# A change to a kernel

A Trainium2 kernel in Tile. Each change is traced through the code before it is run; then its result is given, and at the end why.

## The inputs

From the reference program:

~~~python
D_MODEL = 1024
BATCH = 1
SEQ = 2048
DEPTH = 1
DEC_BATCH = 8
DEC_SEQ = 1
PAST_LEN = 1024
PAGE_SIZE = 128
HEAD_DIM = 128
HEADS_PER_GROUP = 4
GROUPS = ((128, 1), (512, 4), (2048, 16))
N_GROUPS = len(GROUPS)
N_HEADS = N_GROUPS * HEADS_PER_GROUP
ATTN_QKV = N_HEADS * HEAD_DIM
ATTN_OUT = HEADS_PER_GROUP * HEAD_DIM
CONV_CH = D_MODEL // 2
CONV_WIDTH = 31
ALPHA = (2.0 * DEPTH) ** 0.25
BETA = (8.0 * DEPTH) ** -0.25
LN_EPS = 1e-5
NEG = -1e30
IN_SIZES = (ATTN_QKV, ATTN_QKV, ATTN_QKV, ATTN_OUT, 2 * CONV_CH, CONV_CH, D_MODEL, D_MODEL)
IN_COLS = sum(IN_SIZES)
SPLIT_POINTS = tuple(int(s) for s in np.cumsum(IN_SIZES)[:-1])
kernel_name = "hybrid_dilated_swa_conformer_conv_decode_step"
_first_inputs = setup_inputs
_narrow_inputs = setup_inputs
~~~

The reference program's inputs, by name, type and shape:

~~~text
x_prompt: float32 [1, 2048, 1024]
x_sample: float32 [8, 1, 1024]
c_prompt: float32 [1, 1024]
c_sample: float32 [8, 1024]
cache_kv_w128: float32 [8, 128, 2, 4, 128]
cache_kv_w512: float32 [8, 512, 2, 4, 128]
cache_kv_w2048: float32 [8, 1024, 2, 4, 128]
state_conv: float32 [8, 30, 512]
w_c: float32 [1024, 3072]
b_c: float32 [3072]
w_in: float32 [1024, 8704]
b_in: float32 [8704]
conv_w: float32 [31, 512]
conv_b: float32 [512]
conv_norm_g: float32 [512]
conv_norm_b: float32 [512]
w_pa: float32 [512, 1024]
w_pb: float32 [512, 1024]
w_o: float32 [1024, 1024]
ln_g: float32 [1024]
ln_b: float32 [1024]
~~~

## The kernel

This version passes the check below. Parts that the changes do not touch are left out, as marked.

~~~python
import math
from contextlib import ExitStack
import concourse.bass as bass
import concourse.tile as tile
from concourse import mybir
from concourse._compat import with_exitstack
F32 = mybir.dt.float32
F32R = mybir.dt.float32r
AF = mybir.ActivationFunctionType
OP = mybir.AluOpType
AX = mybir.AxisListType
PSUM = bass.MemoryType.PSUM
DRAM = bass.MemoryType.DRAM
P = 128
D = 1024
L = 2048
NB = 8
T = L + NB
KT = D // P
GROUPS = ((128, 1), (512, 4), (2048, 16))
NKEY = (128, 128, 64)
ALPHA = 2.0 ** 0.25
EPS = 1e-5
QSC = 128.0 ** -0.5
BIG = 1e30
UNITS = ((0, 0, 512), (1, 0, 512), (2, 0, 512), (3, 0, 256), (3, 256, 264))
C_Q, C_K, C_V, C_GA, C_UA, C_UG, C_GB, C_MA, C_MB = 0, 12, 24, 36, 40, 44, 48, 52, 60
K_ID, K_TB, K_SB, K_OH, K_END = 0, 128, 384, 707, 771
def slope(g, j):
    return 2.0 ** (-8.0 * (4 * g + j + 1) / 12.0)
def f32(ap):
    return ap.bitcast(F32)
@with_exitstack
def hybrid_layer(ctx: ExitStack, tc: tile.TileContext, I, O):
    nc = tc.nc
    ctx.enter_context(tc.manual_schedule())
    PE, ACT, DVE, POOL = nc.tensor, nc.scalar, nc.vector, nc.gpsimd
    def ld(out, in_):
        nc.sync.dma_start(out, in_)
    clock = {"pe": 0.0, "dve": 0.0}
    def cost(ap, per=1.17, fix=60):
        n = 1
        for s in ap.shape[1:]:
            n *= s
        clock["dve"] += (fix + per * n) / 1000.0
    def vts(out, a, s1, s2, op0, op1=None):
        cost(out, 0.8)
        if op1 is None:
            DVE.tensor_scalar(out, a, s1, None, op0=op0)
        else:
            DVE.tensor_scalar(out, a, s1, s2, op0=op0, op1=op1)
    def vtt(out, a, b, op):
        cost(out)
        DVE.tensor_tensor(out, a, b, op=op)
    def vstt(out, a, s, b, op0, op1):
        cost(out)
        DVE.scalar_tensor_tensor(out, a, s, b, op0=op0, op1=op1)
    def vred(out, a, op, negate=False):
        cost(a)
        DVE.tensor_reduce(out, a, axis=AX.X, op=op, negate=negate)
    def vcopy(out, a):
        cost(out, 1.0)
        DVE.tensor_copy(out, a)
    post = []
    def later(fn):
        post.append(fn)
    def flush():
        fns, post[:] = post[:], []
        for fn in fns:
            fn()
    cst = ctx.enter_context(tc.tile_pool(name="cst", bufs=1))
    hp = ctx.enter_context(tc.tile_pool(name="hp", bufs=1))
    dp = ctx.enter_context(tc.tile_pool(name="dp", bufs=1, space=DRAM))
    wa = ctx.enter_context(tc.tile_pool(name="wa", bufs=2))
    psA_cm = tc.tile_pool(name="psA", bufs=1, space=PSUM)
    psA = psA_cm.__enter__()
    def ps(tag, shape=(P, 512)):
        bufs = {"pm": 3, "S": 2, "PT": 2, "U": 1}[tag]
        return psA.tile(list(shape), F32, name="ps_" + tag, tag=tag, bufs=bufs)
    kc = cst.tile([P, K_SB], F32, name="kc")
    ld(kc, I["consts"][:, :K_SB])
    ident = kc[:, K_ID:K_ID + P]
    tab = kc[:, K_TB:K_TB + 256]
    mhalf = cst.tile([P, 1], F32, name="mhalf")
    DVE.memset(mhalf, -0.5)
    orow = [dp.tile([L, 3, 130], F32, name=f"orow{j}") for j in range(4)]
    og_d = dp.tile([4, P, T], F32, name="og_d")
    cg_d = dp.tile([4, P, T], F32, name="cg_d")
    tm_d = dp.tile([8, P, T], F32, name="tm_d")
    tn_d = dp.tile([8, P, T], F32, name="tn_d")
    smp_d = dp.tile([3, 3, 32, P], F32, name="smp_d")
    gate_d = dp.tile([9, D], F32, name="gate_d")
    def h_tiles(x):
        return [hp.tile([P, KT, 512 if c < 3 else 520], F32R, name=f"h{c}{x}", tag=f"h{c}{x}") for c in range(4)]
    raws, wts = {}, {}
    def w_load(col):
        r = wa.tile([P, 1056], F32, name="raw", tag="raw")[:, :D].rearrange("p (k n) -> p k n", n=P)
        ld(r, I["w_in"][:, col * P:(col + 1) * P].rearrange("(k p) n -> p k n", p=P))
        raws[col] = r
    def w_split(col):
        r = raws.pop(col)
        wH = wa.tile([P, KT, P], F32R, name="wH", tag="wH")
        wL = wa.tile([P, 1056], F32R, name="wL", tag="wL")[:, :D].rearrange("p (k n) -> p k n", n=P)
        ACT.activation(wH, r, AF.Copy)
        POOL.tensor_tensor(wL, r, f32(wH), op=OP.subtract)
        wts[col] = (wH, wL)
    seq = [("ma", 0, 0)]
# ... lines 108 to 119 left out
    n_mid = len(seq)
    seq += [("gb", 2, 0), ("gb", 3, 0)]
    def col_of(t):
        kind, a, b = t
        if kind in "qkv":
            return {"q": C_Q, "k": C_K, "v": C_V}[kind] + 4 * a + b
        return {"ga": C_GA, "ua": C_UA, "ug": C_UG, "gb": C_GB, "ma": C_MA, "mb": C_MB}[kind] + a
    st_cm = tc.tile_pool(name="st", bufs=1, side="right")
    st = st_cm.__enter__()
    ctok = st.tile([9, D], F32, name="ctok", tag="ctok")
    nc.scalar.dma_start(ctok[0:1, :], I["c_prompt"])
    nc.scalar.dma_start(ctok[1:9, :], I["c_sample"])
    def big(name):
        return st.tile([P, D], F32, name=name, tag="big", bufs=12)
    order = [(h, k) for h in range(2) for k in range(KT)]
    wcs, xs = {}, {}
    def wc_load(half, kt):
        wcs[half, kt] = big("wc")
        ld(wcs[half, kt], I["w_c"][kt * P:(kt + 1) * P, half * D:(half + 1) * D])
    def x_load(tt):
        xs[tt] = big("xs")
        ld(xs[tt], I["x_prompt"][0, tt * P:(tt + 1) * P, :])
    for hk in order[:12]:
        wc_load(*hk)
    bnat = st.tile([92, P], F32, name="bnat")
    nc.scalar.dma_start(bnat[0:68, :], I["b_in"].rearrange("(n p) -> n p", p=P))
    nc.scalar.dma_start(bnat[68:92, :], I["b_c"].rearrange("(n p) -> n p", p=P))
    cwn = st.tile([34, 512], F32, name="cwn")
    nc.scalar.dma_start(cwn[0:31, :], I["conv_w"])
    for r, nm in enumerate(("conv_b", "conv_norm_g", "conv_norm_b")):
        nc.scalar.dma_start(cwn[31 + r:32 + r, :], I[nm].rearrange("(o n) -> o n", o=1))
    cT = cst.tile([P, KT, 9], F32, name="cT")
    cHL = st.tile([P, KT, 18], F32R, name="cHL")
    pc = ps("PT", (P, KT, 9))
    for kt in range(KT):
# ... lines 155 to 158 left out
    bT = cst.tile([P, 92], F32, name="bT")
# ... lines 160 to 162 left out
    hbT = cst.tile([P, 68], F32, name="hbT")
    DVE.tensor_scalar(hbT, bT[:, 0:68], 0.5, None, op0=OP.mult)
    qbT = cst.tile([P, 12], F32, name="qbT")
    DVE.tensor_scalar(qbT, bT[:, 0:12], QSC, None, op0=OP.mult)
    cwT = cst.tile([P, 4, 34], F32, name="cwT")
    pw = ps("U", (P, 4, 34))
    for i in range(4):
        PE.transpose(pw[:, i, :], cwn[:, i * P:(i + 1) * P], ident[:34, :34])
    DVE.tensor_copy(cwT, pw)
    cgb = cst.tile([P, 4, 2], F32, name="cgb")
    DVE.tensor_scalar(cgb, cwT[:, :, 32:34], 0.5, None, op0=OP.mult)
    cgb4 = cst.tile([P, 4, 2], F32, name="cgb4")
    DVE.tensor_scalar(cgb4, cwT[:, :, 32:34], 0.25, None, op0=OP.mult)
    wcH = hp.tile([P, 4, D], F32R, name="wcH", tag="h3H")
    wcL = hp.tile([P, 4, D], F32R, name="wcL", tag="h3L")
    modT = [cst.tile([P, KT, 9], F32, name=f"modT{h}") for h in range(2)]
    for h in range(2):
        pmod = [ps("S", (18, 512)) for _ in range(2)]
        for kt in range(KT):
            i = h * KT + kt
            w = wcs.pop((h, kt))
            H, Lo = wcH[:, i % 4, :], wcL[:, i % 4, :]
            ACT.activation(H, w, AF.Copy)
            (POOL if i % 3 == 2 else DVE).tensor_tensor(Lo, w, f32(H), op=OP.subtract)
            if i + 12 < len(order):
                wc_load(*order[i + 12])
            if i == 4:
                w_load(col_of(seq[0]))
                for tt in range(4):
                    x_load(tt)
            for n in range(2):
                ns = slice(n * 512, (n + 1) * 512)
                PE.matmul(pmod[n], cHL[:, kt, :], H[:, ns], start=kt == 0, stop=False, skip_group_check=True)
                PE.matmul(pmod[n][0:9], cHL[:, kt, 0:9], Lo[:, ns], start=False, stop=kt == KT - 1, skip_group_check=True)
        mrow = st.tile([18, D], F32, name="mrow", tag="ctok")
        DVE.tensor_copy(mrow[:, 0:512], pmod[0])
        ACT.activation(mrow[:, 512:D], pmod[1], AF.Copy)
        pt = ps("PT", (P, KT, 18))
        for kt in range(KT):
            PE.transpose(pt[:, kt, :], mrow[:, kt * P:(kt + 1) * P], ident[:18, :18])
        bias = bT[:, 68 + KT * h:68 + KT * (h + 1)][:, :, None].to_broadcast([P, KT, 9])
        DVE.scalar_tensor_tensor(modT[h], pt[:, :, 0:9], float(h), bias, op0=OP.add, op1=OP.add)
        DVE.tensor_tensor(modT[h], modT[h], pt[:, :, 9:18], op=OP.add)
    shT, s1T = modT
    for tt in range(4, 12):
        x_load(tt)
    w_split(col_of(seq[0]))
    w_load(col_of(seq[1]))
    hH, hL = h_tiles("H"), h_tiles("L")
    def h_step(c, kt):
        px = ps(("S", "PT")[kt % 2])
        for i in range(4):
            PE.transpose(px[:, i * P:(i + 1) * P], xs[4 * c + i][:, kt * P:(kt + 1) * P], ident)
        H, Lo = hH[c][:, kt, 0:512], hL[c][:, kt, 0:512]
        tmp = st.tile([P, 512], F32, name="htmp", tag="htmp", bufs=3)
        DVE.tensor_scalar(tmp, px, s1T[:, kt, 0:1], shT[:, kt, 0:1], op0=OP.mult, op1=OP.add)
        ACT.activation(H, tmp, AF.Copy)
        (POOL if kt % 2 else DVE).tensor_tensor(Lo, tmp, f32(H), op=OP.subtract)
        if kt == KT - 1:
            for i in range(4):
                xs.pop(4 * c + i)
    def h_samples():
        xsm = st.tile([9, D], F32, name="xsm", tag="ctok")[:NB]
        ld(xsm, I["x_sample"].rearrange("b s d -> b (s d)"))
        px = ps("U", (P, KT, NB))
        for kt in range(KT):
            PE.transpose(px[:, kt, :], xsm[:, kt * P:(kt + 1) * P], ident[:NB, :NB])
        tmp = st.tile([P, KT, NB], F32, name="hs")
        DVE.tensor_tensor(tmp, px, s1T[:, :, 1:9], op=OP.mult)
        DVE.tensor_tensor(tmp, tmp, shT[:, :, 1:9], op=OP.add)
        ACT.activation(hH[3][:, :, 512:520], tmp, AF.Copy)
        DVE.tensor_tensor(hL[3][:, :, 512:520], tmp, f32(hH[3][:, :, 512:520]), op=OP.subtract)
    sqkv = {n: cst.tile([P, 3, 32], F32, name="s" + n) for n in "qkv"}
    sga = cst.tile([P, 4, NB], F32, name="sga")
    us = cst.tile([P, 4, NB], F32, name="us")
    oT = cst.tile([P, 4, NB], F32, name="oT")
    def products(p, col, c, n0, n, kt):
        wH, wL = wts[col]
        for x, (a, b) in enumerate(((wH, hH), (wH, hL), (wL, hH))):
            PE.matmul(p[:, :n], a[:, kt, :], b[c][:, kt, n0:n0 + n], start=kt == 0 and x == 0, stop=kt == KT - 1 and x == 2)
    pend = []
    def settle():
        fns, pend[:] = pend[:], []
        for fn in fns:
            fn()
    def unit(col, c, n0, n, ev, late=False):
        p = ps("pm")
        for kt in range(KT):
            products(p, col, c, n0, n, kt)
        clock["pe"] += 24 * n / 2400.0
        settle()
        if late:
            pend.append(lambda: ev(p, c, n0, n))
        else:
            ev(p, c, n0, n)
    def permuted(dst, g, c, n0, n):
        if g == 0:
            return dst[:, c * 512 + n0:c * 512 + n0 + n]
        if g == 1:
            v = dst.rearrange("p (r c i) -> p r c i", r=4, c=4)
            return v[:, :, c, n0 // 4:(n0 + n) // 4].rearrange("p r i -> p i r")
        v = dst.rearrange("p (r i) -> p r i", r=16)
        t0 = c * 512 + n0
        return v[:, :, t0 // 16:(t0 + n) // 16].rearrange("p r i -> p i r")
    def ev_qkv(kind, g, j, dst):
        idx = 4 * g + j
        col = {"q": C_Q, "k": C_K, "v": C_V}[kind] + idx
        bias = qbT[:, idx:idx + 1] if kind == "q" else bT[:, col:col + 1]
        sc = QSC if kind == "q" else 1.0
        def ev(p, c, n0, n):
            npr = min(n, 512 * (c + 1) - 512 * c - n0)
            src = p[:, :npr]
            if g:
                src = src.rearrange("p (i r) -> p i r", r=4 if g == 1 else 16)
            ACT.activation(permuted(dst, g, c, n0, npr), src, AF.Identity, bias=bias, scale=sc)
            if n > npr:
                ACT.activation(sqkv[kind].rearrange("p g (b j) -> p g b j", j=4)[:, g, :, j], p[:, npr:n], AF.Identity,
                               bias=bias, scale=sc)
        return ev
    def ev_merge(dst_d, d, col, pool, tag="ev", bufs=2):
        def ev(p, c, n0, n):
            e = pool.tile([P, 512], F32, name="ev", tag=tag, bufs=bufs)
            ACT.activation(e[:, :n], p[:, :n], AF.Tanh, bias=hbT[:, col:col + 1], scale=0.5)
            later(lambda: ld(dst_d[d, :, c * 512 + n0:c * 512 + n0 + n], e[:, :n]))
        return ev
    def ev_ga(j, pool, otp):
        col = C_GA + j
        def ev(p, c, n0, n):
            npr = min(n, 512 - n0)
            th = pool.tile([P, 512], F32, name="th", tag="th", bufs=1)
            ACT.activation(th[:, :n], p[:, :n], AF.Tanh, bias=hbT[:, col:col + 1], scale=0.5)
            e = pool.tile([P, 512], F32, name="ev", tag="ev", bufs=2)
            ACT.activation(e[:, :n], p[:, :n], AF.Identity, bias=bT[:, col:col + 1])
            if n > npr:
                vstt(sga[:, j, :], th[:, npr:n], 1.0, e[:, npr:n], OP.add, OP.mult)
            po = otp(c, n0, npr)
            vtt(e[:, :npr], e[:, :npr], po, OP.mult)
            vstt(e[:, :npr], th[:, :npr], 1.0, e[:, :npr], OP.add, OP.mult)
            later(lambda: ld(og_d[j, :, c * 512 + n0:c * 512 + n0 + npr], e[:, :npr]))
        return ev
    def batches(g):
        if g == 0:
            return [[(n, n > 0) for n in range(2 * b, 2 * b + 2)] for b in range(8)]
        if g == 1:
            out = [[(4 * r, False) for r in range(4)]]
            for c in range(1, 4):
                for r in (0, 2):
                    out.append([(4 * r + c, True), (4 * (r + 1) + c, True)])
            return out
        return [[(r, False) for r in range(4 * b, 4 * b + 4)] for b in range(4)]
    def orow_ap(g, j, blks):
        b0, nb = blks[0][0], len(blks)
        if g == 0:
            return orow[j][:].rearrange("(n q) g x -> q n g x", q=P)[:, b0:b0 + nb, g, :]
        if g == 1:
            v = orow[j][:].rearrange("(c q r) g x -> c q r g x", c=4, r=4)
            r0, c0 = b0 // 4, b0 % 4
            return v[c0, :, r0:r0 + nb, g, :]
        return orow[j][:].rearrange("(q r) g x -> q r g x", r=16)[:, b0:b0 + nb, g, :]
    def attention(g, j, hi, Q, K, V):
# ... lines 323 to 325 left out
        def segs(blks):
            o, s = [], 0
            for b, prev in blks:
                o.append((b, prev, s))
                s += 2 if prev else 1
            return o
        def s_qk(i):
            S = ps("S", (P, 4, P))
# ... lines 334 to 338 left out
            X = ra.tile([P, 4, P], F32, name="X", tag="X", bufs=2)
            mz = ra.tile([P, 4, 2], F32, name="mz", tag="mz", bufs=4)
# ... lines 341 to 356 left out
        def s_tr(i):
            X, mz = stt[i]
            ns = sum(2 if p else 1 for _, p in bts[i])
            pt = ps("PT", (P, 4, P))
            for s in range(ns):
                PE.transpose(pt[:, s, :], X[:, s, :], ident)
            clock["pe"] += 0.11 * ns
            Y = ra.tile([P, 4, P], F32, name="Y", tag="Y", bufs=2)
            ACT.activation(Y[:, :ns, :], pt[:, :ns, :], AF.Copy)
            stt[i][0] = Y
        def s_pv(i):
            Y, mz = stt.pop(i)
            nb = len(bts[i])
            U = ps("U", (P, 4, P))
# ... lines 371 to 376 left out
            Uo = ra.tile([P, 4, 130], F32, name="Uo", tag="Uo", bufs=2)
# ... lines 378 to 391 left out
    def kv_out(which, g, j, r0, nr):
        if g == 0:
            return O["kv_w128_prompt"][0, :, which, j, :][:, None, :]
        if g == 1:
            return O["kv_w512_prompt"][0, :, which, j, :].rearrange("(i r) d -> i r d", r=4)[:, r0:r0 + nr, :]
        return O["kv_w2048_prompt"][0, :, which, j, :].rearrange("(i r) d -> i r d", r=16)[:, r0:r0 + nr, :]
    def k_rows(g, j, K):
        grp = {0: [[15]], 1: [[3, 7, 11, 15]], 2: [list(range(4 * i, 4 * i + 4)) for i in range(4)]}[g]
        for i, bl in enumerate(grp):
            pt = ps("PT", (P, 4, P))
            for s, b in enumerate(bl):
                PE.transpose(pt[:, s, :], K[:, b * P:(b + 1) * P], ident)
            Y = ra.tile([P, 4, P], F32, name="Y", tag="Y", bufs=2)
            nb = len(bl)
            vcopy(Y[:, :nb, :], pt[:, :nb, :])
            later(lambda Y=Y, i=i, nb=nb: ld(kv_out(0, g, j, 4 * i if g == 2 else 0, nb), Y[:, :nb, :]))
            yield
    def v_rows(g, j, vT, V):
        for i in range(4):
            pt = ps("PT", (P, 4, P))
            for s in range(4):
                PE.transpose(pt[:, s, :], vT[:, (4 * i + s) * P:(4 * i + s + 1) * P], ident)
            vcopy(V[:, 4 * i:4 * i + 4, :], pt)
            if i % 2:
                if i == 3:
                    bl = {0: slice(15, 16), 1: slice(3, 16, 4), 2: slice(0, 16)}[g]
                    later(lambda: ld(kv_out(1, g, j, 0, {0: 1, 1: 4, 2: 16}[g]), V[:, bl, :]))
                yield
    def combiner(j, bufs, pool):
        ov = orow[j][:].rearrange("(n q) g x -> q n (g x)", q=P)
        part = {}
        def load(c):
            o = bufs[c % 2].rearrange("p (n g x) -> p n g x", n=4, g=3)
            ld(o.rearrange("p n g x -> p n (g x)"), ov[:, 4 * c:4 * c + 4, :])
            part[c] = o
        def work(c):
            o = part[c]
            sm = pool.tile([P, 32], F32, name="cs", tag="cs", bufs=2)
            M, R = sm[:, 0:4], sm[:, 4:8]
            F = sm[:, 8:20].rearrange("p (n g) -> p n g", g=3)
            Z = sm[:, 20:32].rearrange("p (n g) -> p n g", g=3)
# ... lines 433 to 445 left out
        def out(c, n0, npr):
            po = ps("S")
            for i in range(npr // P):
                PE.transpose(po[:, i * P:(i + 1) * P], part[c][:, n0 // P + i, 0, 0:P], ident)
            clock["pe"] += 0.44
            return po[:, :npr]
        return load, work, out
    lane = []
    done = set()
    def mark(gen, *names):
        yield from gen
        done.update(names)
    def step_lane():
        while lane:
            try:
                next(lane[0])
                return True
            except StopIteration:
                lane.pop(0)
        return False
    def guard(name):
        while name not in done:
            flush()
            assert step_lane() or name in done, name
    conv_lane = []
    def ga_tile(i, j, bufs, pool, ticks):
        load, work, out = combiner(j, bufs, pool)
        ev = ev_ga(j, pool, out)
        load(0)
        load(1)
        for k, (c, n0, n) in enumerate(UNITS):
# ... lines 477 to 486 left out
    def conv_step():
        while conv_lane:
            try:
                next(conv_lane[0])
                return True
            except StopIteration:
                conv_lane.pop(0)
        if ("conv", 3) in done and "tail" not in done:
            done.add("tail")
            lane.append(mark(conv_samples(), "csamp"))
            lane.append(conv_norm())
        return False
    def tick():
        flush()
        step_lane()
        if "csamp" in done:
            step_lane()
        clock["dve"] = max(clock["dve"], clock["pe"] - 8)
        while clock["dve"] < clock["pe"]:
            if not conv_step():
                break
    def prefetch(i, k):
        if k == 1 and i + 1 < len(seq):
            w_split(col_of(seq[i + 1]))
            if i + 2 < len(seq):
                w_load(col_of(seq[i + 2]))
    col = col_of(seq[0])
    ev = ev_merge(tm_d, 0, col, st, "htmp", 3)
    steps = [(c, kt) for c in range(4) for kt in range(KT)]
    AHEAD = 3
    for s in range(len(steps) + AHEAD):
        if s < len(steps):
            h_step(*steps[s])
            if s == KT - 1:
                for tt in range(12, 16):
                    x_load(tt)
            if s == 2 * KT:
                h_samples()
        if s >= AHEAD:
            c, kt = steps[s - AHEAD]
            parts = [(n0, n) for cc, n0, n in UNITS if cc == c]
            if kt == 0:
                pcur = [ps("pm") for _ in parts]
            for p, (n0, n) in zip(pcur, parts):
                products(p, col, c, n0, n, kt)
            if kt == KT - 1:
                flush()
                for p, (n0, n) in zip(pcur, parts):
                    ev(p, c, n0, n)
                prefetch(0, c)
    flush()
    st_cm.__exit__(None, None, None)
    ra_cm = tc.tile_pool(name="ra", bufs=2, side="right")
    ra = ra_cm.__enter__()
    hd = {n: ra.tile([P, L], F32, name="hd_" + n, tag="hd_" + n, bufs=1) for n in ("k0", "k1", "q", "v")}
    Vn = ra.tile([P, 16, P], F32, name="hd_V", tag="hd_V", bufs=1)
    for i in range(1, n_attn):
        kind, a, b = seq[i]
        col = col_of(seq[i])
# ... lines 546 to 568 left out
        for k, (c, n0, n) in enumerate(UNITS):
# ... lines 570 to 584 left out
    r4 = ctx.enter_context(tc.tile_pool(name="r4", bufs=1, side="right"))
    rb_cm = tc.tile_pool(name="rb", bufs=1, side="right")
    rb = rb_cm.__enter__()
    stg = rb.tile([P, 2 * D], F32, name="stg")
    ys = {}
    def ytile(i, dt=F32):
        return r4.tile([P, 2112], dt, name=f"y{i}", tag=f"y{i}")
    def evt(tag="ev", bufs=2):
        return r4.tile([P, 528], F32, name=tag, tag=tag, bufs=bufs)
    def rows_bcast(ap, n):
        return ap.rearrange("(o n) -> o n", o=1).to_broadcast([n, ap.shape[0]])
    def s_attn():
        y2, y3 = ytile(2), ytile(3)
        nat = [y2[:32, 384 * n:384 * (n + 1)].rearrange("p (g d) -> p g d", g=3) for n in range(3)]
        SC = y2[:, 1152:1248].rearrange("p (g r) -> p g r", g=3)
        PT = y2[:, 1248:1344].rearrange("p (g r) -> p g r", g=3)
        Sr = y2[:32, 1344:1667]
        SB = y2[:32, 1667:1990]
        ms = y2[:32, 1990:1998]
        OH = y2[:, 2000:2064].rearrange("p (b m) -> p b m", b=NB)
        ld(SB, I["consts"][:32, K_SB:K_SB + 323])
        ld(OH.rearrange("p b m -> p (b m)"), I["consts"][:, K_OH:K_OH + 64])
        for n, nm in enumerate("qkv"):
            pt = ps("PT", (32, 3, P))
# ... lines 609 to 614 left out
        for g, nm in enumerate(("kv_w128_sample", "kv_w512_sample", "kv_w2048_sample")):
# ... lines 616 to 619 left out
        def rows(g, w, b0, nb):
            v = caches[g][b0:b0 + nb, 0:NKEY[g] * GROUPS[g][1]:GROUPS[g][1], w, :, :]
            return v.rearrange("b r j d -> r b (j d)")
        def k_load(i):
            g, bp = work[i]
            h = i % 2
            kk = y3[:NKEY[g], h * D:(h + 1) * D]
            ld(kk.rearrange("p (b x) -> p b x", b=2), rows(g, 0, 2 * bp, 2))
            qq = stg[:NKEY[g], h * D:(h + 1) * D]
            ld(qq, rows_bcast(smp_d[0, g, 8 * bp:8 * bp + 8, :].rearrange("r d -> (r d)"), NKEY[g]))
            return kk, qq
# ... lines 631 to 639 left out
        def v_load(b):
            t = (y3, stg)[b % 2][:, 0:1536].rearrange("p (g x) -> p g x", g=3)
            for g in range(3):
                ld(t[:NKEY[g], g:g + 1, :], rows(g, 1, b, 1))
            return t
        vt = [v_load(0)]
        pS = ps("PT", (32, 320))
# ... lines 647 to 653 left out
        ACT.activation(Sr, Sr, AF.Exp, bias=ms[:, 0:1], accum_out=ms[:, 1:2])
# ... lines 655 to 658 left out
        pt = ps("PT", (P, 96))
# ... lines 660 to 689 left out
        pt = ps("PT", (P, 64))
# ... lines 691 to 695 left out
        pg = [ps("S", (9, 512)) for _ in range(2)]
        bcg, gr = y3[:9, 0:D], y3[:9, D:2 * D]
        ld(bcg, rows_bcast(I["b_c"][2 * D:3 * D], 9))
        def g_load(kt):
            t = stg[:, (kt % 2) * D:(kt % 2 + 1) * D]
            ld(t, I["w_c"][kt * P:(kt + 1) * P, 2 * D:3 * D])
            return t
        nxt = [g_load(0), g_load(1)]
        yield
        for kt in range(KT):
# ... lines 706 to 717 left out
    def u_rows(i, u):
        pt = ps("PT", (30, 256))
        PE.transpose(pt[:, 0:P], u[:, L:L + 30], ident)
        PE.transpose(pt[:NB, P:2 * P], us[:, i, :], ident)
        e = stg[:30, 256 * i:256 * (i + 1)]
        vcopy(e[:, 0:P], pt[:, 0:P])
        vcopy(e[:NB, P:2 * P], pt[:NB, P:2 * P])
        later(lambda: ld(O["conv_prompt"][0, :, i * P:(i + 1) * P], e[:, 0:P]))
        later(lambda: ld(O["conv_sample"][:, 29, i * P:(i + 1) * P], e[:NB, P:2 * P]))
        yield
    def conv(i, u):
        if i >= 2:
            guard("samples")
        y = ys[i] = ytile(i)
        cw = cwT[:, i, :]
        vts(y[:, :L], u[:, 0:L], cw[:, 0:1], cw[:, 31:32], OP.mult, OP.add)
        yield
        for t in range(1, 31):
            vstt(y[:, :L], u[:, t:t + L], cw[:, t:t + 1], y[:, :L], OP.mult, OP.add)
            yield
        done.add(("conv", i))
# ... lines 739 to 744 left out
            pt = ps("PT", (P, 240))
# ... lines 746 to 755 left out
    def rstd_of(sm, m):
        POOL.tensor_scalar(sm[:m, 2:3], sm[:m, 1:2], EPS, None, op0=OP.add)
        POOL.tensor_tensor(sm[:m, 2:3], sm[:m, 2:3], mhalf[:m], op=OP.pow)
        vstt(sm[:m, 3:4], sm[:m, 0:1], -1.0, sm[:m, 2:3], OP.mult, OP.mult)
    def conv_norm():
        nrm = rb.tile([P, 2080], F32, name="nrm", tag="u", bufs=2)[:, :2048].rearrange("p (t n) -> p t n", t=4)
        for c in range(5):
            tt = [(c * 512 + P * k, P) for k in range(4)] if c < 4 else [(L, NB)]
            nt, n = (4, 512) if c < 4 else (1, NB)
            for k, (t0, m) in enumerate(tt):
                px = ps("S")
                for i in range(4):
                    PE.transpose(px[:m, i * P:(i + 1) * P], ys[i][:, t0:t0 + m], ident)
                sm = r4.tile([P, 4], F32, name="lnm", tag="lnm", bufs=4)
                st6 = r4.tile([P, 6], F32, name="ln6", tag="ln6", bufs=2)
# ... lines 771 to 781 left out
                pt = ps("PT")
# ... lines 783 to 793 left out
    def ev_glu(kind, i, col, u):
        def ev(p, c, n0, n):
            npr = min(n, 512 - n0)
            uv = u[:, 30 + c * 512 + n0:30 + c * 512 + n0 + npr]
            if kind == "ua":
                ACT.activation(uv, p[:, :npr], AF.Identity, bias=hbT[:, col:col + 1], scale=0.5)
                if n > npr:
                    ACT.activation(us[:, i, :], p[:, npr:n], AF.Identity, bias=hbT[:, col:col + 1], scale=0.5)
                return
            th = evt()
            ACT.activation(th[:, :n], p[:, :n], AF.Tanh, bias=hbT[:, col:col + 1], scale=0.5)
            vstt(uv, th[:, :npr], 1.0, uv, OP.add, OP.mult)
            if n > npr:
                vstt(us[:, i, :], th[:, npr:n], 1.0, us[:, i, :], OP.add, OP.mult)
        return ev
    def ev_gb(i, col):
        def ev(p, c, n0, n):
            th = evt("th", 1)
            t0 = c * 512 + n0
            ACT.activation(th[:, :n], p[:, :n], AF.Tanh, bias=hbT[:, col:col + 1], scale=0.5)
            e = evt()
            vstt(e[:, :n], p[:, :n], bT[:, col:col + 1], ys[i][:, t0:t0 + n], OP.add, OP.mult)
            vstt(e[:, :n], th[:, :n], 1.0, e[:, :n], OP.add, OP.mult)
            later(lambda: ld(cg_d[i, :, t0:t0 + n], e[:, :n]))
        return ev
    lane.append(mark(s_attn(), "samples"))
    utile = {}
    for i in range(n_attn, n_mid):
        kind, a, _ = seq[i]
        col = col_of(seq[i])
        if kind == "ua":
# ... lines 825 to 828 left out
            u = utile[a] = rb.tile([P, 2080], F32, name="u", tag="u", bufs=2)
# ... lines 830 to 833 left out
        elif kind in ("ma", "mb"):
            ev = ev_merge(tm_d if kind == "ma" else tn_d, a, col, r4)
        elif kind == "ga":
# ... lines 837 to 839 left out
            ub = rb.tile([P, 2080], F32, name="cmb", tag="u", bufs=2)
# ... lines 841 to 844 left out
        for k, (c, n0, n) in enumerate(UNITS):
# ... lines 846 to 866 left out
    rc = ctx.enter_context(tc.tile_pool(name="rc", bufs=1, side="right"))
    oH, oL, bH, bL = (rc.tile([P, 4, 264], F32R, name=n) for n in ("oH", "oL", "bH", "bL"))
    gs = rc.tile([NB, D], F32, name="gs")
    wC = {}
    pieces = []
    for nm, k0, tag in (("w_pa", 0, 0), ("w_pb", 0, 1), ("w_o", 0, 2), ("w_o", 4, 3)):
        for k in range(4):
            pieces.append((nm, k0 + k, tag, k))
    praw = {}
    def p_load(x):
        nm, kt, tag, k = pieces[x]
        r = wa.tile([P, 1056], F32, name="raw", tag="raw")[:, :D]
        ld(r, I[nm][kt * P:(kt + 1) * P, :])
        praw[x] = r
    def p_split(x):
        nm, kt, tag, k = pieces[x]
        if k == 0:
            wC[tag] = (hp.tile([P, 4, D], F32R, name=f"wc{tag}H", tag=f"h{tag}H"),
                       hp.tile([P, 4, D], F32R, name=f"wc{tag}L", tag=f"h{tag}L"))
        H, Lo = (t[:, k, :] for t in wC[tag])
        r = praw.pop(x)
        ACT.activation(H, r, AF.Copy)
        (DVE if k % 2 else POOL).tensor_tensor(Lo, r, f32(H), op=OP.subtract)
        if x + 2 < len(pieces):
            p_load(x + 2)
    def oc_load(cc):
        t0, n = 256 * cc, 256 if cc < 7 else 264
        for src, H, Lo, eng in ((og_d, oH, oL, DVE), (cg_d, bH, bL, POOL)):
            r = rc.tile([P, 4, 264], F32, name="ocr", tag="ocr")
            ld(r[:, :, :n], src[:].rearrange("j p t -> p j t")[:, :, t0:t0 + n])
            ACT.activation(H[:, :, :n], r[:, :, :n], AF.Copy)
            eng.tensor_tensor(Lo[:, :, :n], r[:, :, :n], f32(H[:, :, :n]), op=OP.subtract)
    pair = [("gb", 2), ("gb", 3)]
    w_split(col_of(seq[n_mid + 1]))
    evs = [ev_gb(a, C_GB + a) for _, a in pair]
    p_load(0)
    p_load(1)
    x_next = 0
    for k, (c, n0, n) in enumerate(UNITS):
        for z in range(2):
            unit(C_GB + 2 + z, c, n0, n, evs[z])
            flush()
            u = 2 * k + z
            lim = {1: 2, 2: 4, 3: 6, 4: 8, 5: 10, 6: 12, 9: 14}.get(u, 0)
            while x_next < lim:
                p_split(x_next)
                x_next += 1
            if u == 5:
                oc_load(0)
    flush()
    psA_cm.__exit__(None, None, None)
    psC = ctx.enter_context(tc.tile_pool(name="psC", bufs=4, space=PSUM))
    yH, yL = ytile(0, F32R), ytile(1, F32R)
    yH, yL = (t.rearrange("p (d n) -> p d n", d=8) for t in (yH, yL))
    yc2, yc3 = ytile(2), ytile(3)
    gate, lng, lnb = yc2[:, 0:D], yc2[:, D:2 * D], yc3[:, 0:D]
    def m_load(cc, h):
        t0, n = 256 * cc, 256 if cc < 7 else 264
        out = []
        for src in (tm_d, tn_d):
            t = wa.tile([P, 1056], F32, name="mrg", tag=("wL", "raw")[h]).rearrange("p (d n) -> p d n", d=4)
            ld(t[:, :, :n], src[4 * h:4 * h + 4, :, t0:t0 + n].rearrange("d p t -> p d t"))
            out.append(t)
        return out
    xbuf = [wa.tile([P, D], F32, name="xr", tag="wH") for _ in range(2)] + [yc3[:, D:2 * D]]
    toks = [(t * P, P) for t in range(16)] + [(L, NB)]
    xt = {}
    def xr_load(t):
        t0, m = toks[t]
        b = xbuf[t % 3][:m]
        ld(b, I["x_prompt"][0, t0:t0 + m, :] if m == P else I["x_sample"].rearrange("b s d -> b (s d)"))
        xt[t] = b
    mg = m_load(0, 0)
    def epilogue(t, py):
        t0, m = toks[t]
        x = xt.pop(t)
        gt = gate if m == P else gs
        st = r4.tile([P, 2, 6], F32, name="st", tag="st", bufs=2)
        sm = r4.tile([P, 4], F32, name="lnm", tag="lnm", bufs=4)
        for h in range(2):
            hs = slice(h * 512, (h + 1) * 512)
            tmp = evt("th", 1)
            vtt(tmp[:m, :512], py[h][:m], gt[:m, hs], OP.mult)
            vstt(x[:, hs], x[:, hs], ALPHA, tmp[:m, :512], OP.mult, OP.add)
            DVE.bn_stats(st[:m, h, :], x[:, hs])
        DVE.bn_aggr(sm[:m, 0:2], st[:m])
        rstd_of(sm, m)
        ACT.activation(x, x, AF.Identity, bias=sm[:m, 3:4], scale=sm[:m, 2:3])
        POOL.tensor_tensor(x, x, lng[:m], op=OP.mult)
        POOL.tensor_tensor(x, x, lnb[:m], op=OP.add)
        dst = O["y_prompt"][0, t0:t0 + m, :] if m == P else O["y_sample"].rearrange("b s d -> b (s d)")
        def store():
            ld(dst, x)
            if t + 3 < len(toks):
                xr_load(t + 3)
        later(store)
    for cc in range(8):
        n = 256 if cc < 7 else 264
        mgn = []
        for d in range(8):
            pp = [psC.tile([P, 512], F32, name="pab", tag="pab") for _ in range(2)]
# ... lines 968 to 974 left out
            e1, e2 = evt(), pp[1]
            tm, tn = mg[2 * (d // 4)][:, d % 4, :n], mg[2 * (d // 4) + 1][:, d % 4, :n]
            vstt(e1[:, :n], tm, 1.0, pp[0][:, :n], OP.add, OP.mult)
            vstt(e2[:, :n], tn, 1.0, pp[1][:, :n], OP.add, OP.mult)
            vtt(e1[:, :n], e1[:, :n], e2[:, :n], OP.add)
            ACT.activation(yH[:, d, :n], e1[:, :n], AF.Copy)
            vtt(yL[:, d, :n], e1[:, :n], f32(yH[:, d, :n]), OP.subtract)
            if cc == 0 and d < 2:
                p_split(14 + d)
                if d:
                    mg += m_load(0, 1)
                    for t in range(3):
                        xr_load(t)
                    ld(gate, rows_bcast(gate_d[0], P))
                    ld(lng, rows_bcast(I["ln_g"], P))
                    ld(lnb, rows_bcast(I["ln_b"], P))
                    ld(gs, gate_d[1:9, :])
            if d == 3:
                flush()
            if cc < 7 and d in (4, 7):
                mgn += m_load(cc + 1, d // 5)
        mg = mgn
        if cc < 7:
            oc_load(cc + 1)
        for t in [2 * cc, 2 * cc + 1] + ([16] if cc == 7 else []):
            c0 = toks[t][0] - 256 * cc
            m = toks[t][1]
            py = [psC.tile([P, 512], F32, name="py", tag="py") for _ in range(2)]
            for d in range(8):
                wH, wL = (w[:, d % 4, :] for w in wC[2 + d // 4])
                first, last = d == 0, d == 7
                for a, w, f, l in ((yH, wH, first, False), (yH, wL, False, False), (yL, wH, False, last)):
# ... lines 1007 to 1010 left out
_INS = ["x_prompt", "x_sample", "c_prompt", "c_sample", "cache_kv_w128", "cache_kv_w512", "cache_kv_w2048", "state_conv",
        "w_c", "b_c", "w_in", "b_in", "conv_w", "conv_b", "conv_norm_g", "conv_norm_b", "w_pa", "w_pb", "w_o", "ln_g",
        "ln_b"]
_OUTS = [("y_prompt", (1, L, D)), ("y_sample", (NB, 1, D)), ("kv_w128_prompt", (1, 128, 2, 4, 128)),
# ... lines 1015 to 1032 left out
def kernel(**inputs):
# ... lines 1034 to 1039 left out
    I = {n: nc.dram_tensor(n, a.shape, mybir.dt.from_np(a.dtype), kind="ExternalInput").ap() for n, a in arrays.items()}
    O = {n: nc.dram_tensor(n, s, F32, kind="ExternalOutput").ap() for n, s in _OUTS}
# ... lines 1042 to 1046 left out
~~~

## The check

Each version is built for the chip and then run in the instruction-level simulator with its race detector on. The run must end, and the outputs must be finite and agree with the reference within bounds. A version can fail by a data race, a semaphore race, a deadlock, NaN or inf, wrong values, a read of memory that it has not written, or a refusal by the build. The simulator fills memory that was never written with NaN and refuses most reads of bytes that still belong to an earlier tile. Tile gives a tile its slot at its first write; tiles of one tag take their slots in the order in which the code first writes them, while other ready work may be reordered; a deadlock over slots is found when the kernel is built. The race detector takes semaphore waits and drains, with what follows from them, as order. Queue order serves between TensorE's matmuls and transposes, except in the row-tile case below; on another engine it does not order a compute instruction's write after an earlier compute instruction's read, whatever the distance. It also counts as data races, when nothing orders them, two engines on one PSUM bank and 32-partition quadrant, reads included; two matmuls from different row tiles of one tiling mode into one bank and quadrant; and two Pool instructions in which different Q7 cores both read or both write the same 16 partitions, the cores being counted from each operand's start partition. A wait on an engine's compute instruction covers its earlier compute instructions. Most reads of SBUF or PSUM bytes last written under another tensor's name are refused, padding included.

## Change 1, to the kernel above

~~~diff
--- before.py
+++ after.py
@@ -90,8 +90,8 @@
     tn_d = dp.tile([8, P, T], F32, name="tn_d")
     smp_d = dp.tile([3, 3, 32, P], F32, name="smp_d")
     gate_d = dp.tile([9, D], F32, name="gate_d")
-    def h_tiles(x):
-        return [hp.tile([P, KT, 512 if c < 3 else 520], F32R, name=f"h{c}{x}", tag=f"h{c}{x}") for c in range(4)]
+    def h_tiles(x, n, c0=0):
+        return [hp.tile([P, KT, 512 if c < 3 else 520], F32R, name=f"h{c}{x}", tag=f"h{c}{x}") for c in range(c0, c0 + n)]
     raws, wts = {}, {}
     def w_load(col):
         r = wa.tile([P, 1056], F32, name="raw", tag="raw")[:, :D].rearrange("p (k n) -> p k n", n=P)
@@ -129,17 +129,19 @@
     ctok = st.tile([9, D], F32, name="ctok", tag="ctok")
     nc.scalar.dma_start(ctok[0:1, :], I["c_prompt"])
     nc.scalar.dma_start(ctok[1:9, :], I["c_sample"])
-    def big(name):
-        return st.tile([P, D], F32, name=name, tag="big", bufs=12)
-    order = [(h, k) for h in range(2) for k in range(KT)]
+    order = [(b, h, k) for b in range(4) for h in range(2) for k in range(2)]
     wcs, xs = {}, {}
-    def wc_load(half, kt):
-        wcs[half, kt] = big("wc")
-        ld(wcs[half, kt], I["w_c"][kt * P:(kt + 1) * P, half * D:(half + 1) * D])
+    def wc_load(b, h, k):
+        wcs[b, h, k] = st.tile([P, 4, 256], F32, name="wc", tag="wc", bufs=4)
+        ld(wcs[b, h, k], I["w_c"][k * 512:(k + 1) * 512, h * D + b * 256:h * D + (b + 1) * 256].rearrange("(k p) n -> p k n", p=P))
     def x_load(tt):
-        xs[tt] = big("xs")
+        xs[tt] = st.tile([P, D], F32, name="xs", tag="xs", bufs=8)
         ld(xs[tt], I["x_prompt"][0, tt * P:(tt + 1) * P, :])
-    for hk in order[:12]:
+    for hk in order[:2]:
+        wc_load(*hk)
+    for tt in range(4):
+        x_load(tt)
+    for hk in order[2:4]:
         wc_load(*hk)
     bnat = st.tile([92, P], F32, name="bnat")
     nc.scalar.dma_start(bnat[0:68, :], I["b_in"].rearrange("(n p) -> n p", p=P))
@@ -173,51 +175,50 @@
     DVE.tensor_scalar(cgb, cwT[:, :, 32:34], 0.5, None, op0=OP.mult)
     cgb4 = cst.tile([P, 4, 2], F32, name="cgb4")
     DVE.tensor_scalar(cgb4, cwT[:, :, 32:34], 0.25, None, op0=OP.mult)
-    wcH = hp.tile([P, 4, D], F32R, name="wcH", tag="h3H")
-    wcL = hp.tile([P, 4, D], F32R, name="wcL", tag="h3L")
-    modT = [cst.tile([P, KT, 9], F32, name=f"modT{h}") for h in range(2)]
-    for h in range(2):
-        pmod = [ps("S", (18, 512)) for _ in range(2)]
-        for kt in range(KT):
-            i = h * KT + kt
-            w = wcs.pop((h, kt))
-            H, Lo = wcH[:, i % 4, :], wcL[:, i % 4, :]
+    wcH = hp.tile([P, 4, 4, 256], F32R, name="wcH", tag="h3H")
+    wcL = hp.tile([P, 4, 4, 256], F32R, name="wcL", tag="h3L")
+    modT = cst.tile([P, 2, KT, 9], F32, name="modT")
+    mbias = cst.tile([P, 2, KT], F32, name="mbias")
+    DVE.tensor_copy(mbias[:, 0, :], bT[:, 68:68 + KT])
+    DVE.tensor_scalar(mbias[:, 1, :], bT[:, 68 + KT:68 + 2 * KT], 1.0, None, op0=OP.add)
+    shT, s1T = modT[:, 0], modT[:, 1]
+    def mod_products(b, h, pmod):
+        for k in range(2):
+            i = 4 * b + 2 * h + k
+            w = wcs.pop((b, h, k))
+            H, Lo = wcH[:, i % 4], wcL[:, i % 4]
             ACT.activation(H, w, AF.Copy)
             (POOL if i % 3 == 2 else DVE).tensor_tensor(Lo, w, f32(H), op=OP.subtract)
-            if i + 12 < len(order):
-                wc_load(*order[i + 12])
-            if i == 4:
-                w_load(col_of(seq[0]))
-                for tt in range(4):
-                    x_load(tt)
-            for n in range(2):
-                ns = slice(n * 512, (n + 1) * 512)
-                PE.matmul(pmod[n], cHL[:, kt, :], H[:, ns], start=kt == 0, stop=False, skip_group_check=True)
-                PE.matmul(pmod[n][0:9], cHL[:, kt, 0:9], Lo[:, ns], start=False, stop=kt == KT - 1, skip_group_check=True)
-        mrow = st.tile([18, D], F32, name="mrow", tag="ctok")
-        DVE.tensor_copy(mrow[:, 0:512], pmod[0])
-        ACT.activation(mrow[:, 512:D], pmod[1], AF.Copy)
-        pt = ps("PT", (P, KT, 18))
-        for kt in range(KT):
-            PE.transpose(pt[:, kt, :], mrow[:, kt * P:(kt + 1) * P], ident[:18, :18])
-        bias = bT[:, 68 + KT * h:68 + KT * (h + 1)][:, :, None].to_broadcast([P, KT, 9])
-        DVE.scalar_tensor_tensor(modT[h], pt[:, :, 0:9], float(h), bias, op0=OP.add, op1=OP.add)
-        DVE.tensor_tensor(modT[h], modT[h], pt[:, :, 9:18], op=OP.add)
-    shT, s1T = modT
-    for tt in range(4, 12):
-        x_load(tt)
-    w_split(col_of(seq[0]))
-    w_load(col_of(seq[1]))
-    hH, hL = h_tiles("H"), h_tiles("L")
+            if i + 4 < len(order):
+                wc_load(*order[i + 4])
+            o = pmod[:, h * 256:(h + 1) * 256]
+            for x in range(4):
+                kt = 4 * k + x
+                PE.matmul(o, cHL[:, kt, :], H[:, x, :], start=kt == 0, stop=False, skip_group_check=True)
+                PE.matmul(o[0:9], cHL[:, kt, 0:9], Lo[:, x, :], start=False, stop=kt == KT - 1, skip_group_check=True)
+    def mod_finish(b, pmod):
+        mrow = st.tile([18, 512], F32, name="mrow", tag="ctok")
+        DVE.tensor_copy(mrow, pmod)
+        pt = ps("PT", (P, 2, 2, 18))
+        for x in range(4):
+            PE.transpose(pt[:, x // 2, x % 2, :], mrow[:, x * P:(x + 1) * P], ident[:18, :18])
+        m = modT[:, :, 2 * b:2 * b + 2, :]
+        DVE.tensor_tensor(m, pt[:, :, :, 0:9], mbias[:, :, 2 * b:2 * b + 2][:, :, :, None].to_broadcast([P, 2, 2, 9]), op=OP.add)
+        DVE.tensor_tensor(m, m, pt[:, :, :, 9:18], op=OP.add)
+    hH, hL = h_tiles("H", 3), h_tiles("L", 3)
+    h_low = []
     def h_step(c, kt):
         px = ps(("S", "PT")[kt % 2])
         for i in range(4):
             PE.transpose(px[:, i * P:(i + 1) * P], xs[4 * c + i][:, kt * P:(kt + 1) * P], ident)
         H, Lo = hH[c][:, kt, 0:512], hL[c][:, kt, 0:512]
-        tmp = st.tile([P, 512], F32, name="htmp", tag="htmp", bufs=3)
+        tmp = st.tile([P, 512], F32, name="htmp", tag="htmp", bufs=4)
         DVE.tensor_scalar(tmp, px, s1T[:, kt, 0:1], shT[:, kt, 0:1], op0=OP.mult, op1=OP.add)
         ACT.activation(H, tmp, AF.Copy)
-        (POOL if kt % 2 else DVE).tensor_tensor(Lo, tmp, f32(H), op=OP.subtract)
+        if h_low:
+            h_low.pop()()
+        eng = DVE if (8 * c + kt) % 3 == 2 else POOL
+        h_low.append(lambda: eng.tensor_tensor(Lo, tmp, f32(H), op=OP.subtract))
         if kt == KT - 1:
             for i in range(4):
                 xs.pop(4 * c + i)
@@ -249,6 +250,8 @@
         p = ps("pm")
         for kt in range(KT):
             products(p, col, c, n0, n, kt)
+            if kt == 3 and n > 300 and "csamp" in done:
+                step_lane()
         clock["pe"] += 24 * n / 2400.0
         settle()
         if late:
@@ -499,8 +502,6 @@
     def tick():
         flush()
         step_lane()
-        if "csamp" in done:
-            step_lane()
         clock["dve"] = max(clock["dve"], clock["pe"] - 8)
         while clock["dve"] < clock["pe"]:
             if not conv_step():
@@ -511,29 +512,54 @@
             if i + 2 < len(seq):
                 w_load(col_of(seq[i + 2]))
     col = col_of(seq[0])
-    ev = ev_merge(tm_d, 0, col, st, "htmp", 3)
+    ev = ev_merge(tm_d, 0, col, st, "htmp", 4)
     steps = [(c, kt) for c in range(4) for kt in range(KT)]
-    AHEAD = 3
-    for s in range(len(steps) + AHEAD):
-        if s < len(steps):
-            h_step(*steps[s])
-            if s == KT - 1:
-                for tt in range(12, 16):
-                    x_load(tt)
-            if s == 2 * KT:
-                h_samples()
-        if s >= AHEAD:
-            c, kt = steps[s - AHEAD]
-            parts = [(n0, n) for cc, n0, n in UNITS if cc == c]
-            if kt == 0:
-                pcur = [ps("pm") for _ in parts]
+    pcur = []
+    def first_products(s):
+        c, kt = steps[s]
+        parts = [(n0, n) for cc, n0, n in UNITS if cc == c]
+        if kt == 0:
+            pcur[:] = [ps("pm") for _ in parts]
+        for p, (n0, n) in zip(pcur, parts):
+            products(p, col, c, n0, n, kt)
+        if kt == KT - 1:
+            flush()
             for p, (n0, n) in zip(pcur, parts):
-                products(p, col, c, n0, n, kt)
-            if kt == KT - 1:
-                flush()
-                for p, (n0, n) in zip(pcur, parts):
-                    ev(p, c, n0, n)
-                prefetch(0, c)
+                ev(p, c, n0, n)
+            prefetch(0, c)
+    w_load(col)
+    at = 0
+    for b in range(4):
+        pmod = ps("S", (18, 512))
+        mod_products(b, 0, pmod)
+        while at < 2 * b - 1:
+            first_products(at)
+            at += 1
+        mod_products(b, 1, pmod)
+        mod_finish(b, pmod)
+        if b == 0:
+            w_split(col)
+            w_load(col_of(seq[1]))
+            for tt in range(4, 8):
+                x_load(tt)
+        h_step(0, 2 * b)
+        h_step(0, 2 * b + 1)
+    for tt in range(8, 12):
+        x_load(tt)
+    hH += h_tiles("H", 1, 3)
+    hL += h_tiles("L", 1, 3)
+    for s in range(KT, len(steps)):
+        h_step(*steps[s])
+        if s == 2 * KT:
+            h_samples()
+            for tt in range(12, 16):
+                x_load(tt)
+        first_products(at)
+        at += 1
+    h_low.pop()()
+    while at < len(steps):
+        first_products(at)
+        at += 1
     flush()
     st_cm.__exit__(None, None, None)
     ra_cm = tc.tile_pool(name="ra", bufs=2, side="right")
@@ -872,62 +898,65 @@
     for nm, k0, tag in (("w_pa", 0, 0), ("w_pb", 0, 1), ("w_o", 0, 2), ("w_o", 4, 3)):
         for k in range(4):
             pieces.append((nm, k0 + k, tag, k))
-    praw = {}
+    wst = [ytile(0), ytile(1)]
+    praw = [wa.tile([P, 1056], F32, name="raw", tag="raw")[:, :D] for _ in range(2)]
+    praw += [wst[(x // 2) % 2][:, (x % 2) * D:(x % 2 + 1) * D] for x in range(14)]
     def p_load(x):
         nm, kt, tag, k = pieces[x]
-        r = wa.tile([P, 1056], F32, name="raw", tag="raw")[:, :D]
-        ld(r, I[nm][kt * P:(kt + 1) * P, :])
-        praw[x] = r
+        ld(praw[x], I[nm][kt * P:(kt + 1) * P, :])
     def p_split(x):
         nm, kt, tag, k = pieces[x]
         if k == 0:
             wC[tag] = (hp.tile([P, 4, D], F32R, name=f"wc{tag}H", tag=f"h{tag}H"),
                        hp.tile([P, 4, D], F32R, name=f"wc{tag}L", tag=f"h{tag}L"))
         H, Lo = (t[:, k, :] for t in wC[tag])
-        r = praw.pop(x)
-        ACT.activation(H, r, AF.Copy)
-        (DVE if k % 2 else POOL).tensor_tensor(Lo, r, f32(H), op=OP.subtract)
-        if x + 2 < len(pieces):
-            p_load(x + 2)
-    def oc_load(cc):
+        ACT.activation(H, praw[x], AF.Copy)
+        (DVE if k % 2 else POOL).tensor_tensor(Lo, praw[x], f32(H), op=OP.subtract)
+        if x >= 2 and x + 4 < len(pieces):
+            p_load(x + 4)
+    ocr = {}
+    def oc_load(cc, z):
         t0, n = 256 * cc, 256 if cc < 7 else 264
-        for src, H, Lo, eng in ((og_d, oH, oL, DVE), (cg_d, bH, bL, POOL)):
-            r = rc.tile([P, 4, 264], F32, name="ocr", tag="ocr")
-            ld(r[:, :, :n], src[:].rearrange("j p t -> p j t")[:, :, t0:t0 + n])
-            ACT.activation(H[:, :, :n], r[:, :, :n], AF.Copy)
-            eng.tensor_tensor(Lo[:, :, :n], r[:, :, :n], f32(H[:, :, :n]), op=OP.subtract)
-    pair = [("gb", 2), ("gb", 3)]
-    w_split(col_of(seq[n_mid + 1]))
-    evs = [ev_gb(a, C_GB + a) for _, a in pair]
-    p_load(0)
-    p_load(1)
-    x_next = 0
-    for k, (c, n0, n) in enumerate(UNITS):
-        for z in range(2):
-            unit(C_GB + 2 + z, c, n0, n, evs[z])
-            flush()
-            u = 2 * k + z
-            lim = {1: 2, 2: 4, 3: 6, 4: 8, 5: 10, 6: 12, 9: 14}.get(u, 0)
-            while x_next < lim:
-                p_split(x_next)
-                x_next += 1
-            if u == 5:
-                oc_load(0)
-    flush()
-    psA_cm.__exit__(None, None, None)
-    psC = ctx.enter_context(tc.tile_pool(name="psC", bufs=4, space=PSUM))
-    yH, yL = ytile(0, F32R), ytile(1, F32R)
-    yH, yL = (t.rearrange("p (d n) -> p d n", d=8) for t in (yH, yL))
-    yc2, yc3 = ytile(2), ytile(3)
-    gate, lng, lnb = yc2[:, 0:D], yc2[:, D:2 * D], yc3[:, 0:D]
+        r = ocr[z] = rc.tile([P, 4, 264], F32, name="ocr", tag="ocr")
+        ld(r[:, :, :n], (og_d, cg_d)[z][:].rearrange("j p t -> p j t")[:, :, t0:t0 + n])
+    def oc_split(cc, z):
+        n = 256 if cc < 7 else 264
+        (H, Lo), r = ((oH, oL), (bH, bL))[z], ocr.pop(z)
+        ACT.activation(H[:, :, :n], r[:, :, :n], AF.Copy)
+        (DVE, POOL)[z].tensor_tensor(Lo[:, :, :n], r[:, :, :n], f32(H[:, :, :n]), op=OP.subtract)
     def m_load(cc, h):
         t0, n = 256 * cc, 256 if cc < 7 else 264
         out = []
         for src in (tm_d, tn_d):
-            t = wa.tile([P, 1056], F32, name="mrg", tag=("wL", "raw")[h]).rearrange("p (d n) -> p d n", d=4)
+            t = wa.tile([P, 1056], F32, name="mrg", tag=("raw", "wL")[h]).rearrange("p (d n) -> p d n", d=4)
             ld(t[:, :, :n], src[4 * h:4 * h + 4, :, t0:t0 + n].rearrange("d p t -> p d t"))
             out.append(t)
         return out
+    w_split(col_of(seq[n_mid + 1]))
+    evs = [ev_gb(a, C_GB + a) for a in (2, 3)]
+    for x in range(6):
+        p_load(x)
+    todo = {1: ["oc_load(0, 0)"], 2: [0, 1], 3: [2, 3, "oc_split(0, 0)", "oc_load(0, 1)"], 4: [4, 5], 5: [6, 7, "m_load"],
+            6: [8, 9, "oc_split(0, 1)"], 7: [10], 8: [11], 9: [12]}
+    mg = []
+    for u in range(2 * len(UNITS)):
+        c, n0, n = UNITS[u // 2]
+        unit(C_GB + 2 + u % 2, c, n0, n, evs[u % 2])
+        flush()
+        for x in todo.get(u, ()):
+            if x == "m_load":
+                mg = m_load(0, 0)
+            elif isinstance(x, int):
+                p_split(x)
+            else:
+                (oc_load if "load" in x else oc_split)(0, int(x[-2]))
+    flush()
+    psA_cm.__exit__(None, None, None)
+    psC = ctx.enter_context(tc.tile_pool(name="psC", bufs=4, space=PSUM))
+    yH, yL = ytile(2, F32R), ytile(3, F32R)
+    yH, yL = (t.rearrange("p (d n) -> p d n", d=8) for t in (yH, yL))
+    yc2, yc3 = ytile(0), ytile(1)
+    gate, lng, lnb = yc2[:, 0:D], yc2[:, D:2 * D], yc3[:, 0:D]
     xbuf = [wa.tile([P, D], F32, name="xr", tag="wH") for _ in range(2)] + [yc3[:, D:2 * D]]
     toks = [(t * P, P) for t in range(16)] + [(L, NB)]
     xt = {}
@@ -936,7 +965,6 @@
         b = xbuf[t % 3][:m]
         ld(b, I["x_prompt"][0, t0:t0 + m, :] if m == P else I["x_sample"].rearrange("b s d -> b (s d)"))
         xt[t] = b
-    mg = m_load(0, 0)
     def epilogue(t, py):
         t0, m = toks[t]
         x = xt.pop(t)
@@ -952,8 +980,11 @@
         DVE.bn_aggr(sm[:m, 0:2], st[:m])
         rstd_of(sm, m)
         ACT.activation(x, x, AF.Identity, bias=sm[:m, 3:4], scale=sm[:m, 2:3])
-        POOL.tensor_tensor(x, x, lng[:m], op=OP.mult)
-        POOL.tensor_tensor(x, x, lnb[:m], op=OP.add)
+        for h in range(2) if t >= 15 else (None,):
+            hs = slice(0, D) if h is None else slice(h * 512, (h + 1) * 512)
+            eng = DVE if h == 0 else POOL
+            eng.tensor_tensor(x[:, hs], x[:, hs], lng[:m, hs], op=OP.mult)
+            eng.tensor_tensor(x[:, hs], x[:, hs], lnb[:m, hs], op=OP.add)
         dst = O["y_prompt"][0, t0:t0 + m, :] if m == P else O["y_sample"].rearrange("b s d -> b (s d)")
         def store():
             ld(dst, x)
@@ -979,9 +1010,9 @@
             vtt(e1[:, :n], e1[:, :n], e2[:, :n], OP.add)
             ACT.activation(yH[:, d, :n], e1[:, :n], AF.Copy)
             vtt(yL[:, d, :n], e1[:, :n], f32(yH[:, d, :n]), OP.subtract)
-            if cc == 0 and d < 2:
-                p_split(14 + d)
-                if d:
+            if cc == 0 and d < 3:
+                p_split(13 + d)
+                if d == 0:
                     mg += m_load(0, 1)
                     for t in range(3):
                         xr_load(t)
@@ -995,8 +1026,10 @@
                 mgn += m_load(cc + 1, d // 5)
         mg = mgn
         if cc < 7:
-            oc_load(cc + 1)
-        for t in [2 * cc, 2 * cc + 1] + ([16] if cc == 7 else []):
+            for z in range(2):
+                oc_load(cc + 1, z)
+                oc_split(cc + 1, z)
+        for t in [2 * cc, 2 * cc + 1] if cc < 7 else [16, 14, 15]:
             c0 = toks[t][0] - 256 * cc
             m = toks[t][1]
             py = [psC.tile([P, 512], F32, name="py", tag="py") for _ in range(2)]
~~~

### Trace

1. Hunks in order.
- `h_tiles` takes a count and a first index.
- Tag `big` becomes `wc` ([P,4,256], 4 bufs) and `xs` (8 bufs).
- `wcH`/`wcL` are reshaped, `modT` is merged, `mbias` is new, and `pmod` holds two groups in one "S" bank.
- `h_step` defers its low half through `h_low`; `htmp` gets 4 bufs.
- `step_lane()` moves from `tick` into `unit` at `kt == 3`.
- The start loop interleaves modulation, `h_step` and `first_products`.
- Weight pieces are staged in `raw` and in `wst` (tags y0, y1), scheduled by `todo`.
- `m_load` swaps tags; `yH`/`yL` move to y2/y3 and `yc2`/`yc3` to y0/y1.
- The epilogue splits between DVE and POOL for t ≥ 15, and the last token order is [16, 14, 15].

2. Does the start phase fit in SBUF? Bytes per partition:
- `hp`: 6×16384 + 2×16640 = 131584. `wcH` is 16384 and fits h3H.
- `wa`: 8448 + 8192 + 8448 = 25088.
- `cst`: about 5376, `mbias` included.
- `st`: 4096 + 16384 + 32768 + 8192 + 512 + 2048 + 576 + 256 = 64832.
- Total: 226880.

This exceeds the 208 KiB usable figure in the Trainium skill, "SBUF — State Buffer", but the old start phase already came to about 224768, so that figure is not the bound here. The unchanged `r4` + `rb` phase holds 33792 + 4224 + 2112 + 320 + 256 + 8192 + 16640 = 65536 on the right side. That is more than the new `st` plus 64 bytes of `mbias`, so the peak barely moves and stays under 229376.

3. Are the modulation indices right? `wc_load(b, h, k)` takes rows `k*512` onward as "(k p) n", so slice x is kt = 4k + x, matching `cHL[:, kt, :]`. Its columns are `h*D + b*256`, which are feature tiles 2b and 2b+1. In `mod_finish`, x = 0,1 are h = 0 and x = 2,3 are h = 1, written to `pt[:, x // 2, x % 2]`. This lines up with `modT[:, :, 2b:2b+2, :]` and `mbias[:, :, 2b:2b+2]`. The +1 goes only to `mbias[:, 1, :]`, as `float(h)` did. Each DVE op has one PSUM input and at most three free dims.

4. Do the two groups in `pmod` spoil each other? Group h = 0 runs kt 0..7 to its `stop` before h = 1 issues `start=kt == 0`. The Trainium skill, "PSUM — Partial Sum Buffer", states that matmuls complete in program order and that the first matmul clears bits, not data. Columns 0:256 are therefore final and stay readable by `DVE.tensor_copy(mrow, pmod)`. The open "pm" group is another tile, hence another bank.

5. Is `hL` written before `first_products` reads it? Each `h_step` emits the previous step's subtract.
- b = 1 runs product 0, with lows written through kt 0.
- b = 2 runs products 1 and 2, with lows through 2.
- b = 3 runs products 3 and 4, with lows through 4.
- s = 8 emits low 7 and runs product 5; s = 31 emits low 30 and runs product 28.
- `h_low.pop()()` emits low 31, then products 29..31 run.

The lambda closes over per-call locals. `h_step(0, 2b)` reads `s1T[:, 2b]` after `mod_finish(b)`. `h_samples` at s = 16 first writes `hH[3]`, after the last `wcH` read at b = 3.

6. Slots in the start phase.
- `wc`: load i+4 follows both reads of piece i.
- `xs`: tiles 8..11 follow `h_step(0, 7)`, and tiles 12..15 at s = 16 follow s = 15.
- `htmp`: one `e` awaits its flush, plus the previous `tmp` and the new `tmp`, so three of four are live. Chunk 3 takes two `e` after all `tmp` are dead.
- `ctok`: each `mrow` is consumed by its transposes before the next is written.
- `raw`: `w_load(col)`, `w_split(col)`, `w_load(seq[1])` keep the old order.

No tag overflows.

7. Staging map, with y = x − 2. Pieces 2,3 go to `wst[0]`, 4,5 to `wst[1]`, and 6 to `wst[0]` first half again. `p_load(x + 4)` overwrites exactly the half that `p_split(x)` has just read. Pieces 12,13 sit in `wst[1]` and 14,15 in `wst[0]`, loaded at u = 7 and u = 8. The h tags are free in time: split 0 at u = 2 (c = 0 ends at u = 1), split 4 at u = 4, split 8 at u = 6, split 12 after unit u = 9. `wst` needs `ys[0]` and `ys[1]` released; the printed last units read only `ys[2]` and `ys[3]`. Lines 846 to 866 are left out.

8. `todo` strings: `x[-2]` gives z, and "m_load" is caught first. `oc_load(0, 1)` at u = 3 reads `cg_d[:, :, 0:256]`, whose rows 2 and 3 are stored by the `flush()` after u = 0 and u = 1. The single `ocr` slot is read by `oc_split(0, 0)` just before. `m_load(0, 0)` at u = 5 takes the two `raw` slots freed at u = 2. `m_load(0, 1)` takes `wL` after u = 9. Later reloads at d = 4 and d = 7 follow the last reads of their tags.

9. Does `ld(gate, ...)` at d = 0 deadlock? It first writes `yc2` (y0), while `wst[0]` is still to be read by `p_split(14)` and `p_split(15)` at d = 1 and 2. The cycle would close only if those splits needed a sync-queue DMA behind the gate load.
- Their inputs were loaded at u = 7 and 8.
- The d = 1, 2 work ahead of them on ACT, DVE and POOL needs `mg[0:2]`, `oH..bL` and `wC[0..1]`, all issued earlier.
- The `ev` slots were freed by the `flush()` before `psC`.
- `mg[2:4]` is issued before the gate load.
- `xr_load(2)` writes y1 after `p_split(13)`, its last reader.

The load waits and then proceeds. `gate` is first read in epilogue 0, after d = 7.

10. `step_lane()` inside `unit` places lane transposes in "S" or "PT" while the group accumulates in "pm", so the banks differ. It fires on three of five units, so `conv_norm` advances more slowly than under `tick`. The lines that order it against `ev_gb` and its slot use are left out.

11. Epilogue. For t ≥ 15, DVE takes columns 0:512 and POOL 512:1024 of SBUF `x`, disjoint and both from partition 0. With the order [16, 14, 15], `xt[16]` comes from the store of t = 13, run by the `flush()` at cc = 7, d = 3; `xt[14]` and `xt[15]` come from the stores of 11 and 12. For t = 16, c0 = 256 and m = 8, inside n = 264. The call site of `epilogue` is left out.

12. No printed line yields a fault. The riskiest new access is the gate load into y0, issued ahead of the last `wst[0]` reads. It is closed by `p_load(x + 4)`, which puts pieces 14 and 15 on the queue before it. Remaining doubt lies in the unseen pacing of `conv_norm` and the narrow space margin. The version is expected to pass.

Verdict before the run: it passes the check (chance of passing: 73 in 100).

### Result

The version passed the check.

## Why change 1 passed

A near version deadlocked:

~~~text
DeadlockException: Deadlock detected!
Tile y0_14208 (needed by I-14244, InstActivation from kernel.py::1011) is waiting for a slot of tag 'y0' (without tag= or offset=, a tile's tag is its name) of pool 'r4' (bufs=1); all of that tag's slots are held by y0_13824.
Tile pab_14327 (needed by I-14329, InstMatmult from kernel.py::1004) is waiting for a slot of tag 'pab' (without tag= or offset=, a tile's tag is its name) of pool 'psC' (bufs=4); all of that tag's slots are held by pab_14259, pab_14260, pab_14293, pab_14294.
[cut]
~~~

From that version to this one:

~~~diff
--- before.py
+++ after.py
@@ -533,5 +533,5 @@
         pmod = ps("S", (18, 512))
         mod_products(b, 0, pmod)
-        while at < 2 * b:
+        while at < 2 * b - 1:
             first_products(at)
             at += 1
@@ -954,7 +954,7 @@
     psA_cm.__exit__(None, None, None)
     psC = ctx.enter_context(tc.tile_pool(name="psC", bufs=4, space=PSUM))
-    yH, yL = ytile(0, F32R), ytile(1, F32R)
+    yH, yL = ytile(2, F32R), ytile(3, F32R)
     yH, yL = (t.rearrange("p (d n) -> p d n", d=8) for t in (yH, yL))
-    yc2, yc3 = ytile(2), ytile(3)
+    yc2, yc3 = ytile(0), ytile(1)
     gate, lng, lnb = yc2[:, 0:D], yc2[:, D:2 * D], yc3[:, 0:D]
     xbuf = [wa.tile([P, D], F32, name="xr", tag="wH") for _ in range(2)] + [yc3[:, D:2 * D]]
~~~

The tightest place is the reuse of tags y0 and y1 (pool `r4`, bufs=1), which now also hold the staging tiles `wst`. By `praw += [wst[(x // 2) % 2]...]`, piece 13 sits in `wst[1]` and pieces 14, 15 in `wst[0]`. They are read by `p_split(13 + d)` at d = 0, 1, 2 of cc = 0.

The rule comes from the check's description: a tile gets its slot at its first write, and waits while an earlier tile holds it.

The near version had `yH, yL = ytile(0, F32R), ytile(1, F32R)`. There `ACT.activation(yH[:, d, :n], ...)` at d = 0 needs the y0 slot. The holder y0_13824 is `wst[0]`, the last y0 tile that the code writes before `yH`; it still has to be read by the ACT copies of `p_split(14)` and `p_split(15)`, which follow on the same engine. The message shows I-14244, an InstActivation, waiting for y0. The `pab` wait of I-14329 likely follows from it. The build gave no program. The other differing line, `while at < 2 * b`, lies in the start phase and takes no part in this wait over y0.

Here `yH, yL = ytile(2, F32R), ytile(3, F32R)` take slots last read by `ev_gb` in the units before. y0 and y1 go to `yc2`, `yc3`, first written by sync-queue loads that nothing in the d ≤ 2 work waits on. The passing kernel before the change had `yH` on y0 safely because its pieces were staged only in `raw`.

On a chip. No chip run of this version is shown, and a pass in the simulator leaves that open.

The trace in hindsight. The forecast was right. Step 9 decided it: it tested the cycle over y0 while `wst[0]` was still unread, and showed that the waiting writer is a DMA that the remaining splits do not depend on. It did not state that `yH` and `yL` find y2 and y3 free, which is the line the near version got wrong, though step 7 had noted the last readers `ys[2]` and `ys[3]`. Step 7 (release of `ys[0]`, `ys[1]`), step 10 (pacing of `conv_norm`) and step 11 (call of `epilogue`) rested on left-out lines. The result settles the space margin and the `conv_norm` pacing for the build and the simulator.

To carry over. Under `manual_schedule`, when a one-slot tag is lent to a staging tile, find the first write of the tag's next tile and check that no remaining read of the staging tile comes after that write on the same engine, or depends on it or on work queued behind it.
